# A change to a kernel

A Trainium2 kernel in raw Bass. Each change is traced through the code before it is run; then its result is given, and at the end why.

## The inputs

From the reference program:

~~~python
D_MODEL = 1024
BATCH = 1
SEQ = 512
DEPTH = 1
DEC_BATCH = 8
DEC_SEQ = 4
PAST_LEN = 2048
PAGE_SIZE = 128
D_MIX = D_MODEL
NSA_WIDTH = D_MIX // 2
GM_WIDTH = D_MIX - NSA_WIDTH
HEAD_DIM = 64
N_HEADS = NSA_WIDTH // HEAD_DIM
N_KV = 2
HPG = N_HEADS // N_KV
KV_WIDTH = N_KV * HEAD_DIM
L_BLK = 64
N_SEL = 16
WINDOW = 512
WIN_QBLK = 128
SEL_QBLK = 16
CMP_HIDDEN = 2 * HEAD_DIM
GM_DIM = 64
GM_GROUPS = GM_WIDTH // GM_DIM
CHUNK = 128
N_EGROUPS = 4
EXPERTS_PER_GROUP = 4
N_EXPERTS = N_EGROUPS * EXPERTS_PER_GROUP
TOP_K = 2
EXPERT_HIDDEN = 512
N_PROJ = NSA_WIDTH + 6 * KV_WIDTH + 3 * N_HEADS + 2 * GM_WIDTH
EPS = 1e-6
NEG_INF = -1e30
kernel_name = 'hymba_gmlp_nsa_hmoe_step'
~~~

The reference program's inputs, by name, type and shape:

~~~text
x_prompt: float32 [1, 512, 1024]
x_sample: float32 [8, 4, 1024]
cache_cmp_kv: float32 [1, 160, 128, 2, 2, 64]
cache_sel_kv: float32 [1, 160, 128, 2, 2, 64]
state_win_kv: float32 [1, 8, 512, 2, 2, 64]
page_table: int32 [8, 16]
norm1_g: float32 [1, 1024]
w_in: float32 [1, 1024, 2328]
pe_cmp: float32 [1, 2, 64, 64]
w_cmp1: float32 [1, 2, 4096, 128]
w_cmp2: float32 [1, 2, 128, 64]
gm_ln_g: float32 [1, 8, 64]
gm_ln_b: float32 [1, 8, 64]
w_spatial: float32 [1, 8, 128, 128]
b_spatial: float32 [1, 8, 128]
out_norm_g: float32 [1, 1024]
w_out: float32 [1, 1024, 1024]
norm2_g: float32 [1, 1024]
w_router_group: float32 [1, 1024, 4]
b_router_group: float32 [1, 4]
w_router_expert: float32 [1, 1024, 16]
b_router_expert: float32 [1, 16]
w_gate_e: float32 [1, 16, 1024, 512]
w_up_e: float32 [1, 16, 1024, 512]
w_down_e: float32 [1, 16, 512, 1024]
final_norm_g: float32 [1024]
~~~

## The kernel

This version passes the check below. Parts that the changes do not touch are left out, as marked.

~~~python
from contextlib import ExitStack
import numpy as np
import concourse.bass as bass
from concourse import mybir
F32 = mybir.dt.float32
I32 = mybir.dt.int32
U32 = mybir.dt.uint32
ALU = mybir.AluOpType
ACT = mybir.ActivationFunctionType
AX = mybir.AxisListType.X
P = 128
D = 1024
# ... lines 13 to 15 left out
NS = NB * NT
TOK = SEQ + NS
PT = SEQ // P
TILES = PT + 1
ROWS = [P] * PT + [NS]
# ... lines 21 to 28 left out
W = 512
GM = 8
# ... lines 31 to 119 left out
    earlier = (i[None, :] < i[:, None]).astype(np.float32).reshape(1, -1)
    return c, alibi, np.repeat(earlier, P, 0)
def hybrid_layer(nc, t, o):
    scratch_h2 = nc.dram_tensor("h2_rows", (TOK, D), F32, kind="Internal").ap()
    scratch_x3 = nc.dram_tensor("x3_rows", (TOK + CAP, D), F32, kind="Internal").ap()
    with ExitStack() as ctx:
# ... lines 126 to 128 left out
        def sem(name):
            if name not in sems:
                sems[name] = ctx.enter_context(nc.semaphore(name))
            return sems[name]
# ... lines 133 to 147 left out
        vcp = sb("vcp", [P, W])
# ... lines 149 to 168 left out
        pb = [ctx.enter_context(nc.psum_tensor(f"pb{i}", [P, 512], F32)) for i in range(8)]
# ... lines 170 to 173 left out
        ug = ugr[:, :].rearrange("p (i n) -> p i n", i=TILES)
        vn = vnr[:, :].rearrange("p (i n) -> p i n", i=TILES)
        ov = vn
# ... lines 177 to 188 left out
        wst = tabs[:, 1024:2048].rearrange("p (g n) -> p g n", g=GM)
        lsq = tabs[:, 2048:2560]
        wss = tabs[0:NS, 2560:2816].rearrange("p (g n) -> p g n", g=GM)
        bst = tabs[:, 2816:2824]
# ... lines 193 to 280 left out
        LAST = len(groups) - 1
        AFTER_SCORES = {5: [("turned", 0, 0)], 6: [("turned", 0, 2)], 19: [("turned", 1, 0)], 20: [("turned", 1, 2)]}
        AFTER_ALL = {0: [("selected", 0, 0)], 1: [("selected", 0, 1)], 2: [("selected", 0, 2)], 3: [("selected", 0, 3)],
                     5: [("turned", 0, 1)], 6: [("turned", 0, 3)], 7: [("values", 0, 0)],
                     8: [("small", 1, 0), ("window", 1, 0)], 10: [("importance", 1, 0)], 11: [("window_turned", 1, 0)],
# ... lines 286 to 294 left out
        def _(sp):
            def load(dst, src, name):
                sp.dma_start(dst, src).then_inc(sem(name), 16)
# ... lines 298 to 322 left out
            load(bst, t["bs_t"], "gm_in")
# ... lines 324 to 353 left out
            def x_rows(i, name):
                load(x2[0:ROWS[i], i, :], t["x"][i * P:i * P + ROWS[i], :], name)
# ... lines 356 to 415 left out
            for i in range(TILES):
                load(x2[0:ROWS[i], i, :], scratch_x3[i * P:i * P + ROWS[i], :], "x3_in%d" % i)
            for i in range(TILES):
                sp.wait_ge(sem("out_ready"), i + 1)
                dst = o[0][i * P:(i + 1) * P, :] if i < PT else o[1]
                sp.dma_start(dst, x2[0:ROWS[i], i, :]).then_inc(sem("stored"), 16)
            sp.wait_ge(sem("stored"), 16 * TILES)
        @block.tensor
        def _(te):
            def mm(out, lhsT, rhs, start=True, stop=True):
                return nc.tensor.matmul(out, lhsT, rhs, start=start, stop=stop)
# ... lines 427 to 491 left out
            def turned(n):
                nb, i = divmod(n, TILES)
                rows = ROWS[i]
# ... lines 495 to 499 left out
                for m in range(turn[nb]):
                    if nb == BLK_Q:
                        src = stg[0:rows, n % 2, 128 * m:128 * m + 128]
                    elif nb == BLK_KC:
                        src = stk[0:rows, i % 4, 128 * m:128 * m + 128] if m < 2 else kvn[0:rows, i, 0:128]
                    else:
                        src = kvn[0:rows, i, 256:384]
                    ins = nc.tensor.transpose(bank[:, 128 * m:128 * m + rows], src, ident[0:rows, 0:rows])
# ... lines 508 to 533 left out
            def window_turned(hf):
                te.wait_ge(sem("pw_ready"), hf + 1)
                te.wait_ge(sem("ptc_out"), hf + 1)
                for m in range(4):
                    nc.tensor.transpose(pb[STREAM][:, 128 * m:128 * m + 128], pwin[:, 128 * m:128 * m + 128], ident)
                te.wait_ge(sem("imp_out"), hf + 1)
                nc.tensor.transpose(pb[SMALL][0:32, 0:128], pwin[:, WIN:WINW], ident).then_inc(sem("win_turned"), 1)
# ... lines 541 to 580 left out
                    ins = mm(out[r, 256:384], ptcs[:, r], kvn[0:32, PT, 128:256], False, True)
                ins.then_inc(sem("samp_pv"), 1)
            def sampled(piece, hf, m):
                if piece == "small":
                    small_scores(hf)
                elif piece == "window":
                    window_scores(hf)
                elif piece == "importance":
                    importance(hf)
                elif piece == "window_turned":
                    window_turned(hf)
                elif piece == "selected":
                    selected_scores(hf, m)
                elif piece == "turned":
                    selected_turned(hf, m)
                else:
                    sampled_values(hf)
            def compressed_scores(c):
                if c == 0:
                    te.wait_ge(sem("pcomp_ready"), 2)
                else:
                    te.wait_ge(sem("pct_out"), 1)
                for k in range(2):
                    at = (2 * c + k) * P
                    out = pb[7][:, 64 * k:64 * k + 64].rearrange("p (g h n) -> p h g n", g=G, h=HPG)
                    for h in range(HPG):
                        ins = mm(out[:, h], qT[:, h, at:at + P], kcp[:, :])
                ins.then_inc(sem("pcs_mm"), 1)
            def compressed_turned(c):
                te.wait_ge(sem("pcp_ready"), c + 1)
# ... lines 611 to 617 stand in the diff
                ins.then_inc(sem("pcv_mm"), 1)
            def scores(s):
                i, b, hs = groups[s]
                n = P * (i + 1)
                if s == 0:
                    te.wait_ge(sem("gm_done"), 1)
                else:
                    te.wait_ge(sem("biased"), units_before[s])
                kt = (ksT, kwT)[b]
                for h in hs:
                    for g in range(G):
                        at = (h - hs[0]) * n
                        ins = mm(pb[g][:, at:at + n], qT[rows_of(g), h, i * P:i * P + P], kt[rows_of(g), 0:n])
                ins.then_inc(sem("score_mm"), 1)
            def turn_probs(s):
# ... lines 633 to 639 stand in the diff
                    for k in range(len(hs)):
                        for m in range(i + 1):
                            at = P * (m * len(hs) + k)
                            ins = nc.tensor.transpose(pb[4 + g][:, at:at + P],
                                                      prob[s % 3][:, g, n * k + P * m:n * k + P * m + P], ident)
                    ins.then_inc(sem("pt_mm"), 1)
            def values(s):
                i, b, hs = groups[s]
                for g in range(G):
                    te.wait_ge(sem("pt_out%d" % g), s + 1)
                pair = 2 * i + b
                if hs[0] == 0:
                    te.wait_ge(sem("pcv_ready"), 4)
                    if pair >= 1:
                        te.wait_ge(sem("oT_ready"), pair)
                n = P * len(hs)
                for m in range(i + 1):
                    for g in range(G):
                        col = 128 + 256 * b + 64 * g
                        ins = mm(pb[6][rows_of(g), P * hs[0]:P * hs[0] + n], kvn[:, m, col:col + 64],
                                 pts[s % 2][:, g, n * m:n * m + n], m == 0, m == i)
                ins.then_inc(sem("pv_mm"), 1)
            def turn_results(pair):
                te.wait_ge(sem("oT_ready"), pair + 1)
                if pair >= 1:
                    te.wait_ge(sem("combined"), pair)
                for h in range(HPG):
                    ins = nc.tensor.transpose(pb[7][:, P * h:P * h + P], oT[:, P * h:P * h + P], ident)
                ins.then_inc(sem("o_turned"), 1)
            project(0)
# ... lines 670 to 691 left out
            compress(1)
            for n in range(2 * TILES, 3 * TILES):
                project(n)
                if n > 2 * TILES:
                    turned(n - 1)
            turned(3 * TILES - 1)
            compress(2)
            for n in range(3 * TILES, 4 * TILES):
                project(n)
            compress(3)
            project(4 * TILES)
            compress_last()
            te.wait_ge(sem("turn_out"), 3 * TILES)
            te.wait_ge(sem("hrep_ready"), 1)
            for g in range(G):
                mm(pb[4][64 * g:64 * g + 64, 0:PBLK], w2[:, 0, :], hp[:, 0, PBLK * g:PBLK * (g + 1)])
            for half in range(2):
                ins = mm(pb[4][64 * half:64 * half + 64, 64:128], hrep, w2[:, 1, :])
            ins.then_inc(sem("comp_mm"), 1)
            project(4 * TILES + 1)
            small_scores(0)
            compressed_scores(0)
            window_scores(0)
            project(4 * TILES + 2)
            compressed_turned(0)
            importance(0)
            project(4 * TILES + 3)
            compressed_scores(1)
            project(4 * TILES + 4)
            te.wait_ge(sem("proj_out"), 5 * TILES)
# ... lines 722 to 732 stand in the diff
                rows = ROWS[i]
                te.wait_ge(sem("mix_ready"), r + 1)
                if r == 0:
                    te.wait_ge(sem("biased"), units_before[LAST + 1])
                else:
                    te.wait_ge(sem("mixT_ready"), 8 * r)
                for k in range(KD):
                    src = (ov, ug)[k // 4][0:rows, i, P * (k % 4):P * (k % 4) + P]
                    ins = nc.tensor.transpose(pb[k // 4][:, P * (k % 4):P * (k % 4) + rows], src,
                                              ident[0:rows, 0:rows])
                ins.then_inc(sem("mix_used"), 1)
            wo = ring[:, 4:6, :].rearrange("p s n -> p (s n)").rearrange("p (k n) -> p k n", k=KD)
            def out_product(r, n):
                i = ORDER[r]
                if n == 0:
                    te.wait_ge(sem("mixT_ready"), 8 * (r + 1))
                    for half in range(2):
                        te.wait_ge(sem("ring_in%d" % (4 + half)), WOUT_LOADS[half])
                    after(te, "x2_ready", 2 * r if r and ORDER[r - 1] == PT else 2 * r - 1)
                else:
                    after(te, "x2_ready", 2 * r)
                if i == PT:
                    for k in range(KD):
                        for q in range(4):
                            ins = mm(pb[4][NS * q:NS * q + NS, 0:256], mixT[r % 2][:, k, 0:NS],
                                     wo[:, k, 256 * q:256 * q + 256], k == 0, k == KD - 1)
                            if k == KD - 1 and q % 2:
                                ins.then_inc(sem("out_mm"), 1)
                    return
                for k in range(KD):
                    ins = mm(pb[4 + n][:, :], mixT[r % 2][:, k, :], wo[:, k, W * n:W * n + W], k == 0, k == KD - 1)
                ins.then_inc(sem("out_mm"), 1)
            def rows_in_columns(r, h):
                i = ORDER[r]
                rows = ROWS[i]
# ... lines 768 to 776 left out
            def router(r):
                rows = ROWS[ORDER[r]]
# ... lines 779 to 781 left out
                    te.wait_ge(sem("router_ready"), 1)
                else:
                    te.wait_ge(sem("logit_out"), r)
                for k in range(KD):
                    ins = mm(pb[7][0:rows, 0:24], h2T[:, k, 0:rows], wrg[:, k, :], k == 0, k == KD - 1)
                ins.then_inc(sem("logit_mm"), 1)
            oh = rt[:, 188:268].rearrange("p (i e) -> p i e", e=E)
            run = rt[:, 268:284]
            def positions(r):
                te.wait_ge(sem("onehot_ready"), r + 1)
                after(te, "in_slot", r)
                if r:
                    mm(pb[6][:, E * r:E * r + E], ones, run, True, False)
                ins = mm(pb[6][:, E * r:E * r + E], cst[:, C_TRI:C_TRI + P], oh[:, r, :], r == 0, True)
                if r == PT:
                    mm(pb[6][:, 96:96 + E], ones, run, True, False)
                    ins = mm(pb[6][:, 96:96 + E], ones, oh[:, r, :], False, True)
                ins.then_inc(sem("pos_mm"), 1)
            def tokens_in_slots(r, first=0):
                te.wait_ge(sem("in_slot"), first + r + 1)
                rows = ROWS[ORDER[r]]
                for k in range(2):
                    ins = mm(pb[1][0:CAP, 0:E], in_slot[0:rows, r, k, 0:CAP],
                             slot_of[0:rows, r, k, 0, :], r == 0 and k == 0, r == PT and k == 1)
                if r == PT:
                    ins.then_inc(sem("slot_mm"), 1)
            def weights_in_slots():
                for r in range(TILES):
                    rows = ROWS[ORDER[r]]
                    for k in range(2):
                        ins = mm(pb[7][0:CAP, 128:128 + E], in_slot[0:rows, r, k, 0:CAP],
# ... lines 813 to 819 stand in the diff
                if 0 <= v - 2 <= LAST:
                    turn_probs(v - 2)
                if v == LAST + 1:
                    mix_turn(0)
                if 0 <= v - 3 <= LAST:
                    values(v - 3)
                if v == 0:
                    compressed_values(1)
                if v >= 4 and pair_ended(v - 4) is not None:
                    turn_results(pair_ended(v - 4))
                for piece in AFTER_ALL.get(v, ()):
                    sampled(*piece)
            out_product(0, 0)
            turn_results(7)
            te.wait_ge(sem("samp_o"), 2)
            for hh in range(H):
                for hf in range(2):
                    at = C_SO + (hf * H + hh) * NS
                    ins = mm(pb[3][0:NS, 64 * hh:64 * hh + 64], cst[:, at:at + NS], osm[:, hf, :], hf == 0, hf == 1)
            ins.then_inc(sem("osamp_mm"), 1)
            mix_turn(1)
            out_product(0, 1)
            mix_turn(2)
            out_product(1, 0)
            rows_in_columns(0, 0)
            rows_in_columns(0, 1)
            out_product(1, 1)
            router(0)
            mix_turn(3)
            out_product(2, 0)
            rows_in_columns(1, 0)
# ... lines 851 to 934 left out
        def _(act):
            A = nc.scalar.activation
            for k in range(KD):
                if k % (KD // 2) == 0:
                    act.wait_ge(sem("x_in%d" % (k > 0)), 16)
                A(sq[k], xT[:, k, :], ACT.Square).then_inc(sem("sq_ready"), 1)
            act.wait_ge(sem("recip"), 1)
            A(rtok, rtok, ACT.Sqrt).then_inc(sem("rstd"), 1)
            def compress(s):
                for c in range(2):
                    act.wait_ge(sem("cmp_mm"), 2 * s + c + 1)
                    bank = pb[6 + c]
                    if c == 0:
                        A(hc[:, c, P * s:P * s + P], bank[:, 0:128], ACT.Gelu_apprx_tanh,
                          bias=peb[:, c:c + 1]).then_inc(sem("hc_ready"), 1)
                        continue
                    for b in range(2):
                        at = P * s + 64 * b
                        ins = A(hc[:, c, at:at + 64].rearrange("p (g j n) -> p j g n", g=G, n=2),
# ... lines 954 to 956 left out
            def samples_projected(nb, n, bank):
# ... lines 958 to 962 left out
                for j in range(4):
                    r = slice(NS * j, NS * j + NS)
                    if nb >= BLK_V:
                        ins = A((vn, ug)[nb - BLK_V][0:NS, PT, P * j:P * j + P], bank[r, 0:P], ACT.Gelu_apprx_tanh,
                                scale=rtok[r, PT:TILES])
                    elif nb == BLK_Q:
                        g, h = j // 2, 2 * (j % 2)
                        ins = A(stg[0:NS, n % 2, :].rearrange("p (h g d) -> p g h d", h=HPG, g=G)[:, g, h:h + 2],
                                bank[r, 0:P].rearrange("p (h d) -> p h d", h=2), ACT.Copy, scale=rsq[r, PT:TILES])
                    elif nb == BLK_KC:
                        dst = stk[0:NS, 0, P * j:P * j + P] if j < 2 else kvn[0:NS, PT, P * (j - 2):P * (j - 1)]
                        ins = A(dst, bank[r, 0:P], ACT.Copy, scale=rtok[r, PT:TILES])
                    else:
                        keys = min(70 * j + 70, 256) - 70 * j
                        ins = A(kvn[0:NS, PT, 256 + 70 * j:256 + 70 * j + keys], bank[r, 0:keys], ACT.Copy,
                                scale=rtok[r, PT:TILES])
                        if j == 3:
                            ins = A(gates[0:NS, PT, :], bank[r, keys:70], ACT.Copy, scale=rtok[r, PT:TILES])
                ins.then_inc(sem("proj_out"), 1)
            def projected(n):
                nb, i = divmod(n, TILES)
                rows = ROWS[i]
# ... lines 985 to 988 left out
                elif nb >= BLK_V:
                    A((vn, ug)[nb - BLK_V][0:rows, i, :], bank[0:rows, :], ACT.Gelu_apprx_tanh, scale=rtok[0:rows, i:i + 1]).then_inc(sem("proj_out"), 1)
                elif nb == BLK_Q:
                    if i >= 2:
                        act.wait_ge(sem("turned"), i - 1)
                    for g in range(G):
                        ins = A(stg[0:rows, n % 2, :].rearrange("p (h g d) -> p g h d", h=HPG, g=G)[:, g],
# ... lines 996 to 998 left out
                elif nb == BLK_KC:
                    if i == 0:
                        act.wait_ge(sem("turned"), TILES)
                    A(stk[0:rows, i % 4, :], bank[0:rows, 0:256], ACT.Copy, scale=rtok[0:rows, i:i + 1])
                    A(kvn[0:rows, i, 0:256], bank[0:rows, 256:512], ACT.Copy, scale=rtok[0:rows, i:i + 1]).then_inc(sem("proj_out"), 1)
                else:
                    A(kvn[0:rows, i, 256:512], bank[0:rows, 0:256], ACT.Copy, scale=rtok[0:rows, i:i + 1])
                    A(gates[0:rows, i, :], bank[0:rows, 256:280], ACT.Copy, scale=rtok[0:rows, i:i + 1]).then_inc(sem("proj_out"), 1)
# ... lines 1007 to 1009 left out
            def compressed_weights(hf):
                act.wait_ge(sem("cmp_biased"), hf + 1)
                A(small[:, 96:128], small[:, 96:128], ACT.Exp, scale=-1.0, bias=small[:, 128:129],
                  accum_out=small[:, 131:132]).then_inc(sem("pc_exp"), 1)
            def window_weights(hf):
                act.wait_ge(sem("win_biased"), hf + 1)
                A(pwin, pwin, ACT.Exp, scale=-1.0, bias=small[:, 130:131],
                  accum_out=small[:, 133:134]).then_inc(sem("pw_ready"), 1)
            def window_turned(hf):
                act.wait_ge(sem("win_turned"), hf + 1)
                nc.scalar.copy(pwin[:, 0:WIN], pb[STREAM][:, :])
                nc.scalar.copy(ptcw, pb[SMALL][0:32, 0:128]).then_inc(sem("ptw_out"), 1)
            def selected_weights(hf):
                act.wait_ge(sem("sel_low"), hf + 1)
                A(psel, psel, ACT.Exp, scale=-1.0, bias=small[:, 129:130],
# ... lines 1025 to 1031 left out
            def sampled(piece, hf, m):
# ... lines 1033 to 1038 left out
                elif piece == "window_turned":
                    window_turned(hf)
# ... lines 1041 to 1044 left out
            def compressed_exp(c):
                act.wait_ge(sem("pcx_ready"), c + 1)
                A(xc, xc, ACT.Exp, scale=-1.0).then_inc(sem("pce_ready"), 1)
            def compressed_out(c):
                act.wait_ge(sem("pcv_mm"), c + 1)
                for k in range(2):
                    nc.scalar.copy(ov[:, 2 * c + k, :], pb[7 - k][:, :]).then_inc(sem("pcv_ready"), 1)
            def exponentials(s):
# ... lines 1053 to 1058 left out
                for h in hs:
                    for g in range(G):
# ... lines 1061 to 1063 left out
                        A(v, v, ACT.Exp, scale=-1.0, bias=rt[:, 160 + u % 32:161 + u % 32],
# ... lines 1065 to 1083 left out
            act.wait_ge(sem("peb_ready"), 1)
            compress(0)
            for n in range(TILES + 2, 2 * TILES):
                projected(n)
            compress(1)
            act.wait_ge(sem("gates_zero"), 1)
            for n in range(2 * TILES, 3 * TILES):
                projected(n)
            act.wait_ge(sem("proj_out"), 3 * TILES)
            A(gates[:, :, :], gates[:, :, :], ACT.Exp, scale=-1.0).then_inc(sem("gate_exp"), 1)
            compress(2)
            for n in range(3 * TILES, 4 * TILES):
                projected(n)
            act.wait_ge(sem("recip"), 2)
            A(lst, lst, ACT.Sqrt).then_inc(sem("rstd"), 1)
            compress(3)
            for c in range(2):
                A(hp[:, c, :].rearrange("p (g i b) -> p i g b", g=G, i=PT),
                  pb[6 + c][:, 128:144].rearrange("p (i g b) -> p i g b", g=G, i=PT), ACT.Gelu_apprx_tanh,
                  bias=peb[:, c:c + 1]).then_inc(sem("pcmp_h"), 1)
            projected(4 * TILES)
            act.wait_ge(sem("comp_mm"), 1)
            for n in range(2):
                ins = nc.scalar.copy(kvn[32 + 32 * n:64 + 32 * n, PT, :], pb[7][32 * n:32 * n + 32, :])
            ins.then_inc(sem("comp_ready"), 1)
            projected(4 * TILES + 1)
            compressed_weights(0)
            compressed_exp(0)
            window_weights(0)
            projected(4 * TILES + 2)
            importance(0)
# ... lines 1115 to 1128 stand in the diff
            def mix_root(part, count):
                act.wait_ge(sem("recip"), count)
                A(part, part, ACT.Sqrt).then_inc(sem("rstd"), 1)
            def mixed(r):
                rows = ROWS[ORDER[r]]
                act.wait_ge(sem("mix_used"), r + 1)
                if r >= 2:
                    act.wait_ge(sem("out_mm"), 2 * (r - 1))
                for k in range(KD):
                    A(mixT[r % 2][:, k, 0:rows], pb[k // 4][:, P * (k % 4):P * (k % 4) + rows],
                      ACT.Copy, scale=vec[:, KD + k:KD + k + 1]).then_inc(sem("mixT_ready"), 1)
            def square_of(r, n):
                i = ORDER[r]
                act.wait_ge(sem("x2_ready"), 2 * r + n + 1)
                after(act, "x2_sq", 2 * r + n)
                A(work[0:ROWS[i], 2560:3072], x2[0:ROWS[i], i, W * n:W * n + W], ACT.Square,
                  accum_out=small[0:ROWS[i], 16 + 2 * i + n:17 + 2 * i + n]).then_inc(sem("x2_sq"), 1)
            def root_of(r):
                i = ORDER[r]
                act.wait_ge(sem("recip"), 5 + r)
                A(small[:, 48 + i:49 + i], small[:, 48 + i:49 + i], ACT.Sqrt).then_inc(sem("rstd"), 1)
            def columns_out(r):
                rows = ROWS[ORDER[r]]
                act.wait_ge(sem("x2_turned"), 2 * r + 1)
                after(act, "logit_mm", r)
                nc.scalar.copy(h2T[:, 0:4, 0:rows],
                               pb[2][:, :].rearrange("p (k n) -> p k n", k=4)[:, :, 0:rows]).then_inc(sem("x2T_ready"), 1)
            for v in range(LAST + 4):
                if v == 1:
                    compressed_out(1)
                for piece in AFTER_SCORES.get(v, ()):
                    sampled(*piece)
                if v <= LAST:
# ... lines 1162 to 1167 stand in the diff
                        mix_square(i, vcp[:, :])
                if v == LAST - 1:
                    mix_root(norms[:, :, 0:3], 3)
                if v == LAST + 1:
                    mixed(0)
                if v >= 3 and pair_ended(v - 3) is not None:
                    results_out(pair_ended(v - 3), v - 3)
                for piece in AFTER_ALL.get(v, ()):
                    sampled(*piece)
            act.wait_ge(sem("osamp_mm"), 1)
            nc.scalar.copy(ov[0:NS, PT, :], pb[3][0:NS, :]).then_inc(sem("osamp_out"), 1)
            act.wait_ge(sem("osamp_out"), 1)
            mix_square(PT, work[0:NS, 2560:3072])
            mixed(1)
            act.wait_ge(sem("combined"), 8)
            mix_square(3, work[:, 2560:3072])
            mix_root(norms[:, :, 3:5], 4)
            act.wait_ge(sem("mix_sq"), 2 * TILES)
            square_of(0, 0)
            square_of(0, 1)
            root_of(0)
            act.wait_ge(sem("attn_done"), 1)
            for r in range(1, PT):
                mixed(r + 1)
                columns_out(r - 1)
                square_of(r, 0)
                square_of(r, 1)
                root_of(r)
            columns_out(3)
            square_of(4, 0)
# ... lines 1198 to 1201 left out
            A(rt[:, 284:304], rt[:, 284:304], ACT.Exp).then_inc(sem("rt_exp"), 1)
            A(rt[:, 304:309], rt[:, 304:309], ACT.Exp).then_inc(sem("rt_exp"), 1)
# ... lines 1204 to 1209 left out
            def silu(n):
# ... lines 1211 to 1213 left out
                A(sg[par][:, :, 0:CAP], pb[2][:, 0:FE * CAP].rearrange("p (f n) -> p f n", f=FE), ACT.Silu).then_inc(sem("silu"), 1)
            def y_out(n):
                act.wait_ge(sem("y_mm"), 2 * n + 1)
                after(act, "y_added", 16 * adds_to(n - 1))
                A((y_last if n == E - 1 else ye[n % 2])[0:CAP, 0:512], pb[4 + 2 * (n % 2)][0:CAP, :], ACT.Copy, scale=slot_w[0:CAP, n:n + 1]).then_inc(sem("y_out0"), 1)
# ... lines 1219 to 1236 left out
            for i in range(TILES + 1):
                if i < TILES:
                    for n in range(2):
                        act.wait_ge(sem("x3_summed"), SUMMED[i][n])
                        A(ring[0:ROWS[i], 2 + i // 4, D * (i % 4) + W * n:D * (i % 4) + W * n + W],
                          x2[0:ROWS[i], i, W * n:W * n + W], ACT.Square,
                          accum_out=small[0:ROWS[i], 2 * i + n:2 * i + n + 1]).then_inc(sem("x3_sq"), 1)
                if i >= 1:
                    act.wait_ge(sem("recip"), 4 + TILES + i)
                    A(small[:, 31 + i:32 + i], small[:, 31 + i:32 + i], ACT.Sqrt).then_inc(sem("rstd"), 1)
        @block.vector
        def _(dve):
# ... lines 1249 to 1262 left out
            for k in range(1, KD):
                link(V.tensor_tensor(sq[0], sq[0], sq[k], ALU.add))
            dve.sem_inc(sem("ss_ready"), 1)
            dve.wait_ge(sem("rs_mm"), 1)
            link(V.tensor_scalar(rtok, pb[6][:, 0:TILES], 1.0 / D, EPS, ALU.mult, ALU.add))
# ... lines 1268 to 1271 left out
            def position_bias():
                dve.wait_ge(sem("pe_in"), 64)
                dve.wait_ge(sem("w1_in"), 16)
                for l in range(32):
                    for c in range(2):
                        if l == 0:
                            ins = V.tensor_scalar(pacc[:, c, :], w1[:, c, l, :], pe[:, c, l:l + 1], None, ALU.mult)
                        else:
                            ins = V.scalar_tensor_tensor(out=pacc[:, c, :], in0=w1[:, c, l, :], scalar=pe[:, c, l:l + 1],
                                                         in1=pacc[:, c, :], op0=ALU.mult, op1=ALU.add)
                    link(ins)
                dve.sem_inc(sem("pacc_ready"), 1)
            def turned(t):
                nb, i = divmod(t + BLK_Q * TILES, TILES)
                rows = ROWS[i]
# ... lines 1287 to 1292 left out
                elif nb == BLK_KC:
                    if i < PT:
                        for c in range(2):
                            src = bank[:, 128 * c:128 * c + 128].rearrange("p (b l q) -> p q l b", b=2, q=2)
                            for g in range(G):
                                for q in range(2):
                                    V.tensor_copy(xp[64 * q:64 * q + 64, c, i, :, 2 * g:2 * g + 2],
                                                  src[64 * g:64 * g + 64, q, :, :])
# ... lines 1301 to 1318 left out
                turned(t)
            dve.wait_ge(sem("gate_exp"), 1)
            gall = gates[:, :, :].rearrange("p i n -> p (i n)")
            link(V.tensor_scalar(gall, gall, 1.0, None, ALU.add))
            link(V.reciprocal(gall, gall))
            dve.sem_inc(sem("gate_ready"), 1)
            dve.wait_ge(sem("gm_in"), 96)
            V.tensor_tensor(wst, wst, cst[:, C_TRI:C_TRI + P][:, None, :].to_broadcast([P, GM, P]), ALU.mult
                            ).then_inc(sem("gm_ready"), 1)
            V.tensor_tensor(wss, wss, cst[0:NS, C_WS:C_WS + NS][:, None, :].to_broadcast([NS, GM, NS]), ALU.mult
                            ).then_inc(sem("gm_ready"), 1)
            link(V.memset(lst, 1.0))
            for i in range(TILES):
                rows = ROWS[i]
                dve.wait_ge(sem("proj_out"), BLK_V * TILES + i + 1)
                v = vn[0:rows, i, :].rearrange("p (g d) -> p g d", g=GM)
                mean, var = small[0:rows, 136:144], lst[0:rows, 8 * i:8 * i + 8]
                link(V.tensor_reduce(mean, v, AX, ALU.add))
                link(V.tensor_scalar(mean, mean, 1.0 / HD, None, ALU.mult))
                link(V.tensor_tensor(v, v, mean[:, :, None].to_broadcast([rows, GM, HD]), ALU.subtract))
                s2 = lsq[0:rows, :].rearrange("p (g d) -> p g d", g=GM)
                link(V.tensor_tensor(s2, v, v, ALU.mult))
                link(V.tensor_reduce(var, s2, AX, ALU.add))
            link(V.tensor_scalar(lst, lst, 1.0 / HD, EPS, ALU.mult, ALU.add))
            V.reciprocal(lst, lst).then_inc(sem("recip"), 1)
            dve.wait_ge(sem("rstd"), 2)
            for i in range(TILES):
                rows = ROWS[i]
                v = vn[0:rows, i, :].rearrange("p (g d) -> p g d", g=GM)
                r = lst[0:rows, 8 * i:8 * i + 8]
                link(V.tensor_tensor(v, v, r[:, :, None].to_broadcast([rows, GM, HD]), ALU.mult))
# ... lines 1350 to 1361 stand in the diff
                link(ins)
                dve.wait_ge(sem("gmv_out"), 16)
                dve.sem_inc(sem("gm_done"), 1)
            mc, ms, mw = (small[:, 128 + k:129 + k] for k in range(3))
            lc, ls, lw = (small[:, 131 + k:132 + k] for k in range(3))
            m2 = small[:, 134:135]
            gr = small[:, 136:139]
            lows = small[:, 140:145]
            pc = small[:, 96:128]
            cur = small[:, 0:32]
            imp = small[:, 56:88]
            def ttr(out, a, b, acc, scale=1.0):
                return V.tensor_tensor_reduce(out, a, b, scale, 3.0e38, ALU.add, ALU.min, acc)
            def small_scores(hf):
                if hf == 0:
                    dve.wait_ge(sem("kvc_first"), 16)
                    dve.wait_ge(sem("kvc_out"), 16 * (TILES - 1))
                link(V.memset(cur, BIG))
                link(V.tensor_copy(cur[:, 16 * hf:16 * hf + 16], cst[:, C_CU:C_CU + 16]))
                dve.wait_ge(sem("samp_small"), hf + 1)
                out = pb[SMALL]
                ttr(pc, out[:, 0:32], cst[:, C_SB:C_SB + BLKS], mc).then_inc(sem("cmp_biased"), 1)
                link(ttr(pwin[:, WIN:WINW], out[:, 32:64], cur, m2))
                link(ttr(psel[:, PAST:SELW], out[:, 64:96], cur, lows[:, 4:5]))
                t24 = small[:, 32:56]
                link(V.tensor_tensor(t24, out[:, 96:120], cst[:, C_HM:C_HM + 24], ALU.mult))
                link(V.tensor_reduce(gr, t24.rearrange("p (b h) -> p b h", b=3), AX, ALU.add))
                dve.wait_ge(sem("pc_exp"), hf + 1)
                link(V.reciprocal(lc, lc))
                V.tensor_scalar(pc, pc, lc, None, ALU.mult).then_inc(sem("pc_norm"), 1)
            def window_scores(hf):
# ... lines 1393 to 1395 left out
            def importance(hf):
# ... lines 1397 to 1405 left out
                link(V.tensor_tensor(penalty, penalty, cst[:, C_BL:C_BL + BLKS], ALU.add))
                link(V.tensor_tensor(psel[:, 0:PAST].rearrange("p (b l) -> p b l", b=BLKS),
                                     penalty[:, :, None].to_broadcast([P, BLKS, L]),
                                     cst[:, C_OF:C_OF + L][:, None, :].to_broadcast([P, BLKS, L]), ALU.add))
# ... lines 1410 to 1416 left out
            def sampled_values(hf):
# ... lines 1418 to 1423 left out
                for m in (1, 2):
                    link(V.scalar_tensor_tensor(out=sacc, in0=out[:, 128 + 128 * m:256 + 128 * m], scalar=gr[:, m:m + 1],
                                                in1=sacc, op0=ALU.mult, op1=ALU.add))
                link(V.tensor_scalar(osm[:, hf, :], sacc[:, 0:64], cst[:, C_GM:C_GM + 1], None, ALU.mult))
                V.scalar_tensor_tensor(out=osm[:, hf, :], in0=sacc[:, 64:128], scalar=cst[:, C_GM + 1:C_GM + 2],
                                       in1=osm[:, hf, :], op0=ALU.mult, op1=ALU.add).then_inc(sem("samp_o"), 1)
# ... lines 1430 to 1465 left out
            def compressed_biased(c):
# ... lines 1467 to 1470 left out
                link(V.tensor_tensor(xc, xc, cst[:, C_PB + 128 * c:C_PB + 128 * c + 128], ALU.add))
# ... lines 1472 to 1474 left out
            def compressed_probs(c):
                dve.wait_ge(sem("pce_ready"), c + 1)
                link(V.tensor_reduce(sm, x3, AX, ALU.add))
# ... lines 1478 to 1483 left out
            def compressed_out(c):
                dve.wait_ge(sem("pct_mm"), c + 1)
                V.tensor_copy(pcT[c], pb[7][:, 128:256]).then_inc(sem("pct_out"), 1)
            def combine(pair):
# ... lines 1488 to 1495 left out
                dve.wait_ge(sem("o_turned"), pair + 1)
                scaled = oT
                link(V.tensor_tensor(scaled.rearrange("p (g h d) -> p g h d", g=G, h=HPG),
                                     pb[7][:, :].rearrange("p (h g d) -> p g h d", g=G, h=HPG),
                                     ri.rearrange("p (g h) -> p g h", g=G)[:, :, :, None].to_broadcast([P, G, HPG, HD]),
                                     ALU.mult))
                V.tensor_tensor(ov[:, i, :], ov[:, i, :], scaled, ALU.add).then_inc(sem("combined"), 1)
                dve.wait_ge(sem("combined"), pair + 1)
            dve.wait_ge(sem("pcmp_h"), 2)
            V.tensor_copy(hrep.rearrange("p (g h n) -> p g h n", g=G, h=HPG),
                          hp[:, 1, :].rearrange("p (g n) -> p g n", g=G)[:, :, None, :].to_broadcast([P, G, HPG, PBLK])
                          ).then_inc(sem("hrep_ready"), 1)
            dve.wait_ge(sem("comp_mm"), 1)
            V.tensor_copy(kcs[:, :], pb[6][:, 0:256]).then_inc(sem("comp_ready"), 1)
            dve.wait_ge(sem("comp_mm"), 2)
            link(V.memset(kcp[:, :], 0.0))
            for g in range(G):
                ins = V.tensor_copy(kcp[rows_of(g), PBLK * g:PBLK * g + PBLK], pb[4][rows_of(g), 0:PBLK])
            ins.then_inc(sem("pcomp_ready"), 1)
            link(V.tensor_copy(small[:, 96:160], pb[4][:, 64:128]))
            V.tensor_tensor(vcp[:, :].rearrange("p (h d) -> p h d", h=H),
                            small[:, 96:160][:, None, :].to_broadcast([P, H, HD]),
                            cst[:, C_VM:C_VM + H][:, :, None].to_broadcast([P, H, HD]), ALU.mult
                            ).then_inc(sem("pcomp_ready"), 1)
            dve.wait_ge(sem("pcomp_ready"), 2)
            small_scores(0)
            compressed_biased(0)
            window_scores(0)
            compressed_probs(0)
            compressed_out(0)
# ... lines 1526 to 1533 stand in the diff
            def mix_scaled(i):
                rows = ROWS[i]
                for m in range(2):
                    v = (ov, ug)[m][0:rows, i, :]
                    ins = V.tensor_scalar(v, v, norms[0:rows, 1 - m, i:i + 1], None, ALU.mult)
                    if m == 0:
                        link(ins)
                ins.then_inc(sem("mix_ready"), 1)
            for v in range(LAST + 6):
                if v <= LAST:
                    bias(v)
                if 0 <= v - 2 <= LAST:
                    probs_out(v - 2)
                if v >= 5 and pair_ended(v - 5) is not None:
                    combine(pair_ended(v - 5))
                if v == LAST - 1:
                    dve.wait_ge(sem("mix_sq"), TILES + 3)
                    mix_mean(norms[:, :, 0:3])
                if v == LAST:
                    dve.wait_ge(sem("rstd"), 3)
                    for i in range(3):
                        mix_scaled(i)
                for piece in AFTER_ALL.get(v, ()):
                    sampled(*piece)
            link(V.memset(small[:, 0:64], 1.0))
            dve.sem_inc(sem("attn_done"), 1)
            dve.wait_ge(sem("mix_sq"), 2 * TILES)
            mix_mean(norms[:, :, 3:5])
            dve.wait_ge(sem("rstd"), 4)
            mix_scaled(PT)
# ... lines 1564 to 1579 left out
            def routing_prepared():
# ... lines 1581 to 1595 left out
                link(V.tensor_scalar(token, token, 1.0, None, ALU.add))
                link(V.tensor_scalar(empty_row, token[:, 0:1], float(TOK), None, ALU.add))
            def residual(r, n):
                i = ORDER[r]
                dve.wait_ge(sem("out_mm"), 2 * r + n + 1)
                if i == PT:
                    for q in (2 * n, 2 * n + 1):
                        v = x2[0:NS, PT, 256 * q:256 * q + 256]
                        ins = V.tensor_tensor(v, pb[4][NS * q:NS * q + NS, 0:256], v, ALU.add)
                else:
                    v = x2[:, i, W * n:W * n + W]
                    ins = V.tensor_tensor(v, pb[4 + n][:, :], v, ALU.add)
                ins.then_inc(sem("x2_ready"), 1)
            def norm_of(r):
# ... lines 1610 to 1612 left out
                link(V.tensor_tensor(rs, small[:, 16 + 2 * i:17 + 2 * i], small[:, 17 + 2 * i:18 + 2 * i], ALU.add))
                link(V.tensor_scalar(rs, rs, 1.0 / D, EPS, ALU.mult, ALU.add))
                V.reciprocal(rs, rs).then_inc(sem("recip"), 1)
                dve.wait_ge(sem("rstd"), 5 + r)
            def normed(r):
                i = ORDER[r]
                rows = ROWS[i]
# ... lines 1620 to 1623 left out
            def columns_out(r):
                rows = ROWS[ORDER[r]]
# ... lines 1626 to 1629 left out
            def chosen_of(r):
                i = ORDER[r]
                rows = ROWS[i]
                lg = logits[:, 24 * r:24 * r + 24]
                dve.wait_ge(sem("logit_mm"), r + 1)
                V.scalar_tensor_tensor(out=lg[0:rows, :], in0=pb[7][0:rows, 0:24], scalar=small[0:rows, 48 + i:49 + i],
                                       in1=brg[0:rows, :], op0=ALU.mult, op1=ALU.add).then_inc(sem("logit_out"), 1)
# ... lines 1637 to 1640 left out
                link(V.tensor_tensor(le.rearrange("p (g e) -> p g e", g=4), lg[:, 8:24].rearrange("p (g e) -> p g e", g=4),
                                     mask4[:, :, None].to_broadcast([P, 4, 4]), ALU.add))
# ... lines 1643 to 1657 left out
            def placed(r):
# ... lines 1659 to 1663 left out
                elif r < PT:
                    link(V.tensor_tensor(run, run, oh[:, r, :], ALU.add))
                link(V.tensor_reduce(pos[:, r, :], prod, AX, ALU.add))
                slots_of(r)
            def slots_of(r):
                rows = ROWS[ORDER[r]]
# ... lines 1670 to 1709 left out
            def token_table(b):
# ... lines 1711 to 1715 left out
                V.scalar_tensor_tensor(out=slot_tokens[0:CAP, E * b:E * b + E], in0=nowhere, scalar=-1.0, in1=found,
                                       op0=ALU.add, op1=ALU.add).then_inc(sem("slots_ready"), 1)
# ... lines 1718 to 1722 left out
            link(V.tensor_reduce(gsum, ge, AX, ALU.add))
            link(V.reciprocal(gsum, gsum))
            link(V.tensor_scalar(w1c, ex2, 1.0, None, ALU.add))
# ... lines 1726 to 1776 left out
            with dve.If(more != 0):
                for b in range(1, PASSES):
                    V.tensor_scalar(rt[:, 440:450], rt[:, 440:450], -float(CAP), None, ALU.add).then_inc(sem("nowhere"), 1)
# ... lines 1780 to 1787 left out
            def summed(i, n):
# ... lines 1789 to 1793 left out
                if i == PT:
                    for q in (2 * n, 2 * n + 1):
                        v = x2[0:NS, PT, 256 * q:256 * q + 256]
                        ins = V.tensor_tensor(v, bank[NS * (q % 2):NS * (q % 2) + NS, 0:256], v, ALU.add)
                else:
                    v = x2[:, i, W * n:W * n + W]
                    ins = V.tensor_tensor(v, bank[:, :], v, ALU.add)
                ins.then_inc(sem("x3_summed"), 1)
            def mean_square(i):
                dve.wait_ge(sem("x3_sq"), 2 * i + 2)
                rs = small[:, 32 + i:33 + i]
                link(V.tensor_tensor(rs, small[:, 2 * i:2 * i + 1], small[:, 2 * i + 1:2 * i + 2], ALU.add))
                link(V.tensor_scalar(rs, rs, 1.0 / D, EPS, ALU.mult, ALU.add))
                V.reciprocal(rs, rs).then_inc(sem("recip"), 1)
            def last_norm(i):
                rows = ROWS[i]
# ... lines 1810 to 1835 left out
        def _(po):
            def store(dst, src, name, n=16):
                po.dma_start(dst, src).then_inc(sem(name), 16)
# ... lines 1839 to 1851 left out
            for i in range(TILES):
                po.wait_ge(sem("proj_out"), BLK_KC * TILES + i + 1)
                dst = o[2][i * P:i * P + P] if i < PT else o[3]
                po.dma_start(dst, stk[0:ROWS[i], i % 4, :]).then_inc(sem("kvc_first" if i == 0 else "kvc_out"), 16)
            half_pages(2)
            for i in range(TILES):
                rows = ROWS[i]
# ... lines 1859 to 1867 left out
            po.dma_start(o[8], vn[0:NS, PT, :]).then_inc(sem("gmv_out"), 16)
# ... lines 1869 to 1878 left out
            def rows_stored(r):
                i = ORDER[r]
                rows = ROWS[i]
# ... lines 1882 to 1902 left out
            def added(n):
# ... lines 1904 to 1906 left out
                po.indirect_dma_start(scratch_x3, bass.IndirectOffsetOnAxis(slot_tokens[0:CAP, n:n + 1].bitcast(U32), 0),
                                      ye[n % 2][0:CAP, :], None, compute_op=ALU.add).then_inc(sem("y_added"), 16)
# ... lines 1909 to 1934 left out
def _layouts(inp):
# ... lines 1936 to 1938 left out
    consts, alibi, earlier = constants()
# ... lines 1940 to 1944 left out
    return {
# ... lines 1946 to 1957 left out
        "ws_t": ws.transpose(2, 0, 1).reshape(P, GM * P),
        "ws_s": np.tile(ws[:, :NT, :NT].transpose(2, 0, 1), (NB, 1, NB)).reshape(NS, GM * NS),
# ... lines 1960 to 1970 left out
_SHAPES = [(1, SEQ, D), (NB, NT, D)] + [(1, 1, SEQ, 2, G, HD), (1, NB, NT, 2, G, HD)] * 3 + [(1, NB, NT, GM, HD)]
# ... lines 1972 to 1986 left out
~~~

## The check

Each version is built for the chip and then run in the instruction-level simulator with its race detector on. The run must end, and the outputs must be finite and agree with the reference within bounds. A version can fail by a data race, a semaphore race, a deadlock, NaN or inf, wrong values, a read of memory that it has not written, or a refusal by the build. The simulator fills memory that was never written with NaN and refuses most reads of bytes that still belong to an earlier tile.

## Change 1, to the kernel above

~~~diff
--- before.py
+++ after.py
@@ -611,7 +611,7 @@
                 nc.tensor.transpose(pb[7][:, 128:256], xc, ident).then_inc(sem("pct_mm"), 1)
             def compressed_values(c):
                 te.wait_ge(sem("pct_out"), 2)
-                te.wait_ge(sem("gm_done"), 1)
+                te.wait_ge(sem("gm_done"), 3)
                 after(te, "pcv_ready", 2 * c)
                 for k in range(2):
                     ins = mm(pb[7 - k][:, :], pcT[c][rows_of(k), :], vcp[rows_of(k), :])
@@ -633,7 +633,9 @@
                 i, b, hs = groups[s]
                 n = P * (i + 1)
                 te.wait_ge(sem("probs"), units_before[s + 1])
-                if s >= 1:
+                if s == 0:
+                    te.wait_ge(sem("gm_done"), 2)
+                else:
                     te.wait_ge(sem("pt_out0"), s)
                     te.wait_ge(sem("pt_out1"), s)
                 for g in range(G):
@@ -722,11 +724,14 @@
             te.wait_ge(sem("gm_ready"), 3)
             te.wait_ge(sem("comp_ready"), 2)
             for g in range(GM):
-                mm(pb[(0, 1, 4, 5)[g // 2]][:, 256 * (g % 2):256 * (g % 2) + 256], wst[:, g, :], vn[:, 0:PT, 64 * g:64 * g + 64])
+                mm(pb[(0, 1, 4, 5)[g // 2]][:, 256 * (g % 2):256 * (g % 2) + 256], wst[:, g, :], vn[:, 0:PT, 64 * g:64 * g + 64]
+                   ).then_inc(sem("gm_mm"), 1)
+            for g in range(GM):
                 ins = mm(pb[6][0:NS, 64 * g:64 * g + 64], wss[:, g, :], vn[0:NS, PT, 64 * g:64 * g + 64])
             ins.then_inc(sem("gm_mm"), 1)
             compressed_turned(1)
             window_turned(0)
+            scores(0)
             compressed_values(0)
             def mix_turn(r):
                 i = ORDER[r]
@@ -813,7 +818,7 @@
                                  slot_of[0:rows, r, k, 1, :], r == 0 and k == 0, r == PT and k == 1)
                 ins.then_inc(sem("slot_mm"), 1)
             for v in range(LAST + 4):
-                if v <= LAST:
+                if 0 < v <= LAST:
                     scores(v)
                 for piece in AFTER_SCORES.get(v, ()):
                     sampled(*piece)
@@ -1115,14 +1120,13 @@
             projected(4 * TILES + 3)
             projected(4 * TILES + 4)
             compressed_exp(1)
-            act.wait_ge(sem("gm_done"), 1)
-            for i in range(TILES):
+            window_turned(0)
+            act.wait_ge(sem("gm_done"), 3)
+            compressed_out(0)
+            def gated_square(i):
                 after(act, "mix_sq", i)
-                A(ov[0:ROWS[i], i, :], ug[0:ROWS[i], i, :], ACT.Square,
+                A(vcp[0:ROWS[i], :], ug[0:ROWS[i], i, :], ACT.Square,
                   accum_out=rt[0:ROWS[i], 362 + i:363 + i]).then_inc(sem("mix_sq"), 1)
-            window_turned(0)
-            act.wait_ge(sem("mix_sq"), TILES)
-            compressed_out(0)
             def mix_square(i, junk):
                 act.wait_ge(sem("mix_sq"), TILES + ORDER.index(i))
                 A(junk, ov[0:ROWS[i], i, :], ACT.Square, accum_out=rt[0:ROWS[i], 367 + i:368 + i]).then_inc(sem("mix_sq"), 1)
@@ -1162,6 +1166,8 @@
                     exponentials(v)
                 if 0 <= v - 2 <= LAST:
                     probs_out(v - 2)
+                if 2 <= v < 2 + TILES:
+                    gated_square(v - 2)
                 if v == LAST - 2:
                     act.wait_ge(sem("combined"), 6)
                     for i in range(3):
@@ -1350,12 +1356,16 @@
                 link(V.tensor_tensor(vn[0:rows, i, :], vn[0:rows, i, :], lng[0:rows, :], ALU.mult))
                 link(V.tensor_tensor(vn[0:rows, i, :], vn[0:rows, i, :], lnb[0:rows, :], ALU.add))
             dve.sem_inc(sem("gm_ready"), 1)
-            def gating():
-                dve.wait_ge(sem("gm_mm"), 1)
-                for g in range(GM):
+            def gating(groups_now):
+                for g in groups_now:
+                    dve.wait_ge(sem("gm_mm"), g + 1)
                     u = ug[:, 0:PT, 64 * g:64 * g + 64]
                     src = pb[(0, 1, 4, 5)[g // 2]][:, 256 * (g % 2):256 * (g % 2) + 256].rearrange("p (c d) -> p c d", c=PT)
-                    V.scalar_tensor_tensor(out=u, in0=src, scalar=bst[:, g:g + 1], in1=u, op0=ALU.add, op1=ALU.mult)
+                    ins = V.scalar_tensor_tensor(out=u, in0=src, scalar=bst[:, g:g + 1], in1=u, op0=ALU.add, op1=ALU.mult)
+                ins.then_inc(sem("gm_done"), 1)
+            def gating_samples():
+                dve.wait_ge(sem("gm_mm"), GM + 1)
+                for g in range(GM):
                     u = ug[0:NS, PT, 64 * g:64 * g + 64]
                     ins = V.scalar_tensor_tensor(out=u, in0=pb[6][0:NS, 64 * g:64 * g + 64], scalar=bss[:, g:g + 1], in1=u,
                                                  op0=ALU.add, op1=ALU.mult)
@@ -1526,8 +1536,10 @@
             importance(0)
             compressed_biased(1)
             compressed_probs(1)
-            gating()
+            gating(range(0, 4))
+            gating(range(4, GM))
             compressed_out(1)
+            gating_samples()
             def mix_mean(part):
                 link(V.tensor_scalar(part, part, 1.0 / W, EPS, ALU.mult, ALU.add))
                 V.reciprocal(part, part).then_inc(sem("recip"), 1)
~~~

### Trace

1. Hunks in the diff's order.
 - `compressed_values`: its `gm_done` wait goes from 1 to 3 (writes pb[7], pb[6]).
 - `turn_probs(0)`: new wait `gm_done` 2 (pb[4], pb[5]).
 - Gating matmuls: each of the 8 groups increments `gm_mm`, the samples follow in a second loop (pb[6]), and `scores(0)` is issued before `compressed_values(0)`.
 - Main TensorE loop: `scores` is skipped at v = 0.
 - ScalarE: `window_turned(0)` moves up, then a wait for `gm_done` 3 and `compressed_out(0)`. The squares become `gated_square`, with junk output in `vcp` instead of `ov`.
 - ScalarE loop: `gated_square(v - 2)` runs for v = 2..6.
 - VectorE: `gating` is split in two, with a wait per group; `gating_samples` is separate.
 - VectorE call order: groups 0-3, groups 4-7, `compressed_out(1)`, samples.

2. `gm_done` counts. `gating(range(0, 4))` ends in `ins.then_inc(sem("gm_done"), 1)`, giving 1. The call for 4..7 gives 2. `gating_samples` keeps `link(ins)`, `dve.wait_ge(sem("gmv_out"), 16)` and `dve.sem_inc(sem("gm_done"), 1)`, giving 3. All three increments come from VectorE, whose queue is strict FIFO. `scores(0)` waits for 1 and overwrites pb[0] and pb[1]; groups 0..3 map to (0, 0, 1, 1), so both banks are drained. `turn_probs(0)` waits for 2 and overwrites pb[4] and pb[5], read by groups 4..7. `compressed_values` waits for 3 before pb[6], which the samples use. These thresholds match.

3. Could the new order deadlock? TensorE issues eight group matmuls, eight sample matmuls (`gm_mm` = 9), `compressed_turned(1)`, `window_turned(0)`, `scores(0)`, then `compressed_values(0)`. The last waits for `pct_out` 2 and `gm_done` 3. VectorE's `compressed_out(1)` waits for `pct_mm` 2, from `compressed_turned(1)`, whose `pcp_ready` 2 belongs to `compressed_probs(1)`, ahead of gating. `scores(0)` needs only the first half of gating. `gating_samples` waits for `GM + 1` = 9, which is reached. ScalarE's `window_turned(0)` needs `win_turned` 1, issued before `scores(0)`; the `pw_ready` it depends on came from `window_weights(0)` earlier. No printed cycle appears. The `gmv_out` store's own waits are left out, as before.

4. Is `vcp` still live when it becomes junk? Its readers are `compressed_values(0)` and `(1)`. TensorE issues the second at v = 0. ScalarE at v = 1 runs `compressed_out(1)`, which waits for `pcv_mm` 2. The first `gated_square` comes at v = 2 on that same queue, so both readers have completed. Later trips chain through `after(act, "mix_sq", i)`, and `mix_square` waits for `TILES + ORDER.index(i)`, at least 5, before reusing `vcp`. The WAW is ordered.

5. Is `ug` final at `gated_square`? ScalarE has waited for `gm_done` 3, after all gating including sample rows. `mix_scaled` changes `ug` from v = LAST, behind `mix_sq` TILES + 3 = 8 and `rstd` 3. Sums 362..366 have been produced by then. The `ov` writes of `compressed_out(0)` also follow `gm_done` 3, hence every gating matmul's read of the aliased `vn`, and `gmv_out`. This closes.

6. Does the per-group wait order VectorE against TensorE by bank? The matmul for g = 0 writes `pb[0][:, 0:256]` and increments `gm_mm` to 1. The matmul for g = 1 writes `pb[0][:, 256:512]` and increments to 2. VectorE at g = 0 runs `dve.wait_ge(sem("gm_mm"), g + 1)`, that is 1, and reads `pb[0][:, 0:256]` on all 128 partitions. Nothing makes the g = 1 matmul wait for that read, and nothing makes the read wait for count 2.

7. The same count on other trips. At g = 2 the wait is 3, the read is pb[1] columns 0..255, and matmul 3 writes columns 256..511 of pb[1] before count 4. At g = 4 the wait is 5 and matmul 5 targets pb[4]. At g = 6 the wait is 7 and matmul 7 targets pb[5]. Odd g waits for g + 1, by which time the bank's second matmul is done. So four pairs are exposed: all quadrants, same bank, disjoint columns. The Trainium skill on PSUM states that a TensorE write and a VectorE read in one bank × 32-partition quadrant collide even on disjoint columns, that hardware does not arbitrate, and that guarding must be by bank × quadrant. The old single `gm_mm` wait came after all matmuls and covered this.

8. Does another dependency order them indirectly? Before gating VectorE runs `compressed_probs(1)`, which waits for `pce_ready` 2 from ScalarE's `compressed_exp(1)`. That follows `projected(4 * TILES + 4)`. TensorE's matmuls follow `proj_out` 5 * TILES, the same projection's increment. So both chains start from one event: one exponential and a few VectorE operations against the group matmuls. No semaphore from matmul 1, 3, 5 or 7 lies on VectorE's path before the even reads. `pcs_mm` 2 precedes the gating matmuls. The pair is unordered; whether it overlaps in a given run depends on timing. By contrast, `out_product` for PT releases half a bank early but leaves the other half in different quadrants, which the rule permits.

9. Remaining places. pb[6] is read by the samples only after count 9, and `compressed_turned(1)` uses pb[7], so those banks are clean. `scores(0)` after `gm_done` 1 cannot meet a pb[0] or pb[1] read from groups 4..7. Waits on `gm_done` in left-out lines cannot be tested.

10. Weighing: the counts, `vcp` reuse and progress close. The remaining fault is the even-group read beside the odd-group matmul in one bank, unordered in four places. It would surface as a PSUM bank conflict if the detector judges by ordering, or by time when VectorE arrives early; with late arrival under a time-based check it could pass. The forecast is a race on pb[0] first.

Verdict before the run: it fails with a data race (chance of passing: 35 in 100).

### Result

The version failed with a data race.

~~~text
PsumBankConflict: PSUM bank conflict (core 0): DVE READ(pb0) and the earlier PE WRITE(pb0) both use PSUM bank 0, partitions 0-31, and nothing orders them: the earlier instruction is PE instruction #694 and engine DVE is only synchronized with PE instructions through #693.
Prior Instruction I-3062 :  PE Matmult out=[dt.float32@pb0_set+256:[[512, 128], [1, 256]]] in=[dt.float32@vnr_set+64:[[2560, 128], [512, 4], [1, 64]], dt.float32@tabs_set+1152:[[4096, 128], [1, 128]]] start_tensor_calc=True stop_tensor_calc=True tile_size=(128, 128) tile_position=(0, 0)  update:S[gm_mm]++1
Current Instruction I-7395 : DVE TensorScalarPtr wait:S[gm_mm]>=1 out=[dt.float32@ugr_set:[[2560, 128], [512, 4], [1, 64]]] in=[dt.float32@pb0_set:[[512, 128], [1, 256]], dt.float32@tabs_set+2816:[[4096, 128], [1, 1]], dt.float32@ugr_set:[[2560, 128], [512, 4], [1, 64]]] op0=AluOpType.add reverse0=False op1=AluOpType.mult reverse1=False apply_transpose=False is_tensor_scalar_addr=False is_scalar_tensor_tensor=True is_tensor_tensor_scan=False negate_second_output=False 
~~~

## Trying a fix

Step 6 found this fault: matmul #694 writes `pb0_set+256`, the g = 1 half, while the VectorE read of `pb0` carries only `S[gm_mm]>=1`, reaching #693. The wait must count both matmuls of the bank; rounding up in `gating` covers all four pairs of step 7.

~~~diff
--- before.py
+++ after.py
@@ -1359,5 +1359,5 @@
             def gating(groups_now):
                 for g in groups_now:
-                    dve.wait_ge(sem("gm_mm"), g + 1)
+                    dve.wait_ge(sem("gm_mm"), g + 2 - g % 2)
                     u = ug[:, 0:PT, 64 * g:64 * g + 64]
                     src = pb[(0, 1, 4, 5)[g // 2]][:, 256 * (g % 2):256 * (g % 2) + 256].rearrange("p (c d) -> p c d", c=PT)
~~~

The waits become 2, 2, 4, 4, 6, 6, 8, 8, so each bank's second matmul is counted before its first read. All eight increments come before TensorE's next wait on VectorE's later work, so no deadlock is added, and the samples keep 9. The gating stays split in two. The remaining risk is a left-out line that still takes `gm_done` 1 for the end of all gating, or a fault in the moved ScalarE work that the first message hid. Chance of passing: 80 in 100.

The patched version passed the check.

The run confirms that counts 2, 2, 4, 4, 6, 6, 8, 8 remove the conflict; the patched version was not run on a chip. The patch cures the fault. It gives up only the overlap of an even group's read with its bank partner's matmul, which the rule forbids; the split gating stays. The printed lines show no other place to mend. Waits on `gm_done` in left-out lines remain unread, and no run tested the other hunks alone.

## Why change 1 failed

A TensorE write and a VectorE read must be ordered whenever they share a PSUM bank and quadrant, even at disjoint columns. The check enforces this, and the Trainium skill's PSUM page measured such pairs: error 1004 and mostly wrong reads. A run on a chip would go wrong in this way whenever the two overlap; how often they would was not measured here. Before the change the single increment sat on the last sample matmul, so one wait covered every group matmul.

The trace in hindsight. The forecast was right. Steps 6 and 7 decided it, and step 8 rightly looked for an indirect order and found none. The message settles step 10's open doubt about a check by ordering or by time: "nothing orders them". The pass of the patched version, which changes only this wait, supports the closures on `gm_done` counts, `vcp` reuse and progress in steps 2 to 5 in the simulator. Step 3 rested partly on left-out lines, for the increment of `pcp_ready` and for the waits before the store that raises `gmv_out`.

To carry over. When one semaphore increment after a batch of matmuls is split into one per matmul, check that each VectorE or ScalarE access is ordered, before or after, against every matmul that writes its PSUM bank and quadrants, not only against those that write the columns it touches.
